# A change to a kernel

A Trainium2 kernel in raw Bass. Each change is traced through the code before it is run; then its result is given, and at the end why.

## The inputs

From the reference program:

~~~python
D_MODEL = 1024
BATCH = 1
SEQ = 256
DEPTH = 1
EPS = 1e-6
GRID_W = 64
D_MIX = D_MODEL
GLA_HEADS = 4
GLA_DK = 64
GLA_DV = 128
GLA_KEY_WIDTH = GLA_HEADS * GLA_DK
GLA_WIDTH = GLA_HEADS * GLA_DV
GLA_GATE_RANK = 16
GLA_GATE_NORM = 16.0
GLA_CHUNK = 64
ATT_HEADS = 8
ATT_KV_HEADS = 2
ATT_HEAD_DIM = 64
ATT_WIDTH = ATT_HEADS * ATT_HEAD_DIM
ATT_KV_WIDTH = ATT_KV_HEADS * ATT_HEAD_DIM
Q_BLOCK = 128
ROPE_THETA = 10000.0
N_GROUPS = 8
EXPERTS_PER_GROUP = 8
N_EXPERTS = N_GROUPS * EXPERTS_PER_GROUP
TOP_K = 2
D_EXPERT = 512
MOE_BLOCK = 128
IN_SIZES = (GLA_KEY_WIDTH, GLA_KEY_WIDTH, GLA_WIDTH, GLA_WIDTH,
            GLA_GATE_RANK, GLA_GATE_RANK,
            ATT_WIDTH, ATT_KV_WIDTH, ATT_KV_WIDTH)
D_IN = 2336
N_MEM = 256
NORM_EPS = 1e-6
NEG_INF = -1e30
MIX_WIDTH = D_MODEL
MOBA_WIDTH = MIX_WIDTH // 2
RET_WIDTH = MIX_WIDTH - MOBA_WIDTH
MOBA_HEAD_DIM = 64
MOBA_HEADS = MOBA_WIDTH // MOBA_HEAD_DIM
MOBA_BLOCK = 256
MOBA_TOPK = 3
MOBA_Q_BLOCK = 32
def setup_inputs(seed=0):
    out = dict(first_inputs(seed))
    for name, value in second_inputs(seed + 1).items():
        if name != "x":
            out[name + "_2"] = value
    return out
def setup_inputs(seed=0):
    import zlib
    import numpy as np
    out = dict(_drawn_inputs(seed))
    spreads = {}
    factors = {'gla_up_fwd_bias': 2.936,
     'gla_out_gain': 3.78,
     'q_norm_gain': 2.859,
     'k_norm_gain': 2.768,
     'b_group': 4.863,
     'b_expert': 5.897,
     'att_out_gain': 4.025,
     'norm2_gain': 2.816}
    for name, (base, spread) in spreads.items():
        noise = np.random.default_rng([zlib.crc32(name.encode()), seed]).standard_normal(out[name].shape)
        drawn = base * np.exp(spread * noise) if base else spread * noise
        out[name] = __import__('jax').numpy.asarray(drawn.astype(out[name].dtype))
    for name, factor in factors.items():
        out[name] = (out[name] * factor).astype(out[name].dtype)
    return out
~~~

## The kernel

This version passes the check below. Parts that the changes do not touch are left out, as marked.

~~~python
from contextlib import ExitStack
import numpy as np
import concourse.bass as bass
from concourse import mybir
F32 = mybir.dt.float32
I32 = mybir.dt.int32
ALU = mybir.AluOpType
ACT = mybir.ActivationFunctionType
AX = mybir.AxisListType
P = 128
SEQ, D = 256, 1024
TT = SEQ // P
KD = D // P
EPS = 1e-6
GLA_H, GLA_DK, GLA_DV, GLA_CHUNK, GLA_RANK = 4, 64, 128, 64, 16
GATE_NORM = 16.0
GQA_H, GQA_KV, HD = 8, 2, 64
NG, EPG, NE, F_EXP = 8, 8, 64, 512
D_IN = 2336
C_GQ, C_GK, C_GV, C_GG, C_Z, C_AQ, C_AK, C_AV = 0, 256, 512, 1024, 1536, 1568, 2080, 2208
D_IN2 = 3072
# ... lines 22 to 29 stand in the diff
D_FF = 2816
KF = D_FF // P
GU_COLS = 256
# ... lines 33 to 35 left out
RING, SLOT = 6, 4096
TOK = 32
BATCH = 4
NB = NE // BATCH
MAX_ROUNDS = SEQ // TOK
# ... lines 41 to 48 stand in the diff
def shape_constants():
    f = np.float32
    i = np.arange(P)
    s, t = i[:, None], i[None, :]
    same = (s // GLA_CHUNK) == (t // GLA_CHUNK)
    half = GLA_CHUNK // 2
    fwd = same & (s <= t)
    bwd = same & (s >= t)
    ref_f = same & (s % GLA_CHUNK <= half - 1)
    ref_b = same & (s % GLA_CHUNK >= half)
# ... lines 59 to 73 stand in the diff
    ang = np.concatenate([(pos // 64).astype(f)[:, None] * inv, (pos % 64).astype(f)[:, None] * inv], -1).astype(f)
    cos, sin = np.cos(ang).astype(f), np.sin(ang).astype(f)
    by_tile = lambda a: a.reshape(TT, P, -1).transpose(1, 0, 2).reshape(P, -1)
    cols["gqa_cos"] = by_tile(np.repeat(cos, 2, axis=1))
    cols["gqa_sin"] = by_tile(sin)
    cols["gqa_nsin"] = by_tile(-sin)
    at, n = {}, 0
    for name, a in cols.items():
        at[name] = (n, n + a.shape[1])
        n += a.shape[1]
    c1 = np.concatenate([np.asarray(a, f) for a in cols.values()], 1)
# ... lines 85 to 104 left out
    mask = np.concatenate([fwd, fwd, bwd, bwd], 1).astype(np.int32)
    return c1, at, c2, at2, mask
def build(nc, t_in, consts, out):
    c1_at, c2_at = consts["c1_at"], consts["c2_at"]
    with ExitStack() as ctx:
        def sb(name, cols, dt=F32):
            return ctx.enter_context(nc.sbuf_tensor(name, [P, cols], dt))
# ... lines 112 to 137 left out
        def S(name):
            name = counted.get(name, (name,))[0]
            if name not in sems:
                sems[name] = ctx.enter_context(nc.semaphore(name))
            return sems[name]
        def at(name, value):
            _, base, stride = counted.get(name, (name, 0, 1))
            return S(name), base + stride * value
        ring = sb("ring", RING * SLOT)
        x = sb("x", TT * D).rearrange("p (t d) -> p t d", t=TT)
        xn = sb("xn", TT * D).rearrange("p (t d) -> p t d", t=TT)
        xT_ = sb("xT", KD * SEQ)
        xT = xT_.rearrange("p (k s) -> p k s", k=KD)
        mix_ = sb("mix", TT * D)
        mix = mix_.rearrange("p (t d) -> p t d", t=TT)
        big = sb("big", 6144)
# ... lines 154 to 160 stand in the diff
        stat = sb("stat", 128)
        rounds_i = sb("rounds_i", 1, I32)
        def C1(name, lo=0, hi=None):
            a, b = c1_at[name]
            return c1[:, a + lo:(b if hi is None else a + hi)]
# ... lines 166 to 168 left out
        ident = C1("ident")
        bank = [ctx.enter_context(nc.psum_tensor(f"bank{i}", [P, 512], F32)) for i in range(8)]
# ... lines 171 to 173 left out
        def slot(g):
            return ring[:, (g % RING) * SLOT:(g % RING + 1) * SLOT]
        proj = big[:, 0:TT * D_IN].rearrange("p (t c) -> p t c", t=TT)
# ... lines 177 to 185 left out
        gla_sg = aux[:, 3072:4096].rearrange("p (t c) -> p t c", t=TT)
        scratch = slot(SCRATCH)
        scores = scratch[:, 0:2048].rearrange("p (h c) -> p h c", h=GLA_H)
# ... lines 189 to 203 left out
        o_att = scratch[:, 3072:4096].rearrange("p (t c) -> p t c", t=TT)
# ... lines 205 to 207 left out
        cut_at = [0]
        def cut(n):
            cut_at[0] += n
# ... lines 211 to 221 stand in the diff
        slots_now = cut(TOK)
        rounds_f = cut(8)
        sel = cut(2 * P).rearrange("p (t s) -> p t s", t=TT)
        sel_gate = cut(2 * P).rearrange("p (t s) -> p t s", t=TT)
        sel_gateT = cut(2 * P)
        xg = cut(KD * P).rearrange("p (k s) -> p k s", k=KD)
# ... lines 228 to 235 stand in the diff
        c_v = aux[:, 0:2048].rearrange("p (t d) -> p t d", t=TT)
        mem = row_gain
# ... lines 238 to 243 stand in the diff
        post_scratch = slot(POST_SCRATCH)
        m_qT = post_scratch[:, 0:1024].rearrange("p (r s) -> p r s", r=4)
        m_kT = post_scratch[:, 1024:2048].rearrange("p (r s) -> p r s", r=4)
        m_probs = post_scratch[:, 2048:3072].rearrange("p (i c) -> p i c", i=2)
        m_probsT = post_scratch[:, 3072:3584]
        r_qT = aux[:, 2048:2560].rearrange("p (r s) -> p r s", r=2)
        r_kT = aux[:, 2560:3072].rearrange("p (r s) -> p r s", r=2)
        probs2 = aux[:, 3072:3584].rearrange("p (i c) -> p i c", i=2)
        probsT2 = aux[:, 3584:4096].rearrange("p (i c) -> p i c", i=2)
        r_scores = aux[:, 6144:7680].rearrange("p (h c) -> p h c", h=RET_H)
# ... lines 254 to 259 left out
        ffT = big[:, 0:KF * SEQ].rearrange("p (k s) -> p k s", k=KF)
        down_T = 2 * [aux[:, 0:3072], aux[:, 3072:6144]] + [aux[:, 0:3072], aux[:, 6144:7680]]
        down_S = [post_scratch[:, 1024 * n:1024 * (n + 1)] for n in range(4)] + [c2[:, 0:1024], c2[:, 1024:1536]]
        down_p1 = c2[:, 1536:2048]
        down_V, down_Q, down_R = row_gain[:, 1, 0:512], row_gain[:, 1, 512:1024], big[:, 5632:6144]
# ... lines 265 to 267 left out
        x_rows = t_in["x"][0].rearrange("(t p) d -> p t d", p=P)
        mem_rows = t_in["mem_2"][0].rearrange("(t p) d -> p t d", p=P)
        out_rows = out[0].rearrange("(t p) d -> p t d", p=P)
# ... lines 271 to 277 stand in the diff
            post.append((chunks(w)[:, :, c:c + 512], lambda s: s.rearrange("p (k c) -> p k c", k=KD), signal, value))
        for u, c in enumerate(IN2_UNITS):
            cols_unit(t_in["w_in_2"][0], c, "in2_mm", 2 * u + 2)
        for u in range(2):
            cols_unit(t_in["w_out_2"][0], 512 * u, "out2_mm", TT + u + 1)
        for u in range(2):
            cols_unit(t_in["w_cq_2"][0], 512 * u, "cq_mm", 2 * u + 2)
        for u in range(2):
            cols_unit(t_in["w_co_2"][0], 512 * u, "co_mm", TT + u + 1)
        for u in range(N_GU):
            w = t_in["w_gate_up_2"][0]
# ... lines 289 to 294 left out
        def down_parts(n):
# ... lines 296 to 298 left out
            rows = [down_S[n][:, P * h * i:P * h * (i + 1)].rearrange("p (k s) -> p k s", k=h) for i in range(4)]
# ... lines 300 to 307 left out
        def _(sp):
            for t in range(TT):
                sp.dma_start(x[:, t, :], x_rows[:, t, :]).then_inc(S(f"x_in{t}"), 16)
            for g, (c, n) in enumerate(IN_UNITS):
                src = chunks(t_in["w_in"][0])[:, :, c:c + n]
                dst = slot(g)[:, 0:KD * n].rearrange("p (k c) -> p k c", k=KD)
                if g == 0:
                    sp.dma_start(dst[:, 0:4, :], src[:, 0:4, :]).then_inc(S("w1_first"), 16)
                    sp.dma_start(dst[:, 4:8, :], src[:, 4:8, :]).then_inc(S("w1_in0"), 16)
                else:
# ... lines 318 to 324 stand in the diff
                part, _ = MOE_UNITS[u]
                w = t_in["w_" + part][0, expert].rearrange("e (p k) c -> p (e k c)", p=P)
                sp.dma_start(slot(PRE_UNITS + u), w).then_inc(S(f"moe_in{u % RING}"), 16)
            def moe_slot_free(u, done):
                part, q = MOE_UNITS[u - RING]
                n = done + q + 1 if u >= RING else done - BATCH + q + 1
# ... lines 331 to 337 stand in the diff
                    sp.wait_ge(*at("mix_n", TT))
# ... lines 339 to 352 stand in the diff
                    moe_load(u, experts_of(b, u))
                for u in range(RING):
                    moe_slot_free(u, b * BATCH + BATCH)
                    moe_load(u, experts_of(b + 1, u))
            for u in range(RING, 2 * RING):
                moe_slot_free(u, (NB - 1) * BATCH)
                moe_load(u, experts_of(NB - 1, u))
            sp.wait_ge(*at("rounds_ready", 1))
            rounds = sp.value_load(rounds_i[0:1, 0:1], min_val=1, max_val=MAX_ROUNDS)
            with sp.If(rounds > 1):
                with sp.Fori(1, rounds) as c, sp.Fori(0, NB) as b:
# ... lines 364 to 366 left out
            for u, (src, view, signal, value) in enumerate(post):
                if u < POST_RING:
                    part, q = MOE_UNITS[RING + (POST_SLOTS[u] - G2) % RING]
                    sp.wait_ge(S("moe_d" if part == "down" else "moe_gu"), rounds * NE + (q + 2 - BATCH))
                else:
                    sp.wait_ge(*at(post[u - POST_RING][2], post[u - POST_RING][3]))
                dst = view(post_slot(u))
                if isinstance(src, tuple):
                    for w in range(2):
                        sp.dma_start(dst[:, :, w, :], src[w]).then_inc(S(f"w2_in{u % POST_RING}"), 16)
                else:
                    h = src.shape[1] // 2
                    sp.dma_start(dst[:, 0:h, :], src[:, 0:h, :]).then_inc(S(f"w2_in{u % POST_RING}"), 16)
                    sp.dma_start(dst[:, h:, :], src[:, h:, :]).then_inc(S(f"w2_in{u % POST_RING}"), 16)
            for t in range(TT):
                sp.wait_ge(*at("ffn_x", t + 1))
                sp.dma_start(out_rows[:, t, :], x[:, t, :]).then_inc(S("stored"), 16)
            sp.wait_ge(*at("stored", 16 * TT))
        @block.gpsimd
        def _(pool):
            def load(dst, src, name):
                pool.dma_start(dst, src).then_inc(S(name), 16)
# ... lines 389 to 411 left out
            for t in range(TT):
                rstd_tile("n1", t, 0)
# ... lines 414 to 420 stand in the diff
            for t in range(TT):
                rstd_tile("mm", t, 36)
# ... lines 423 to 427 left out
            load(row_gain[:, 1, :], t_in["final_gain"].rearrange("(o d) -> o d", o=1).to_broadcast([P, D]), "finalgain_in")
            rstd_tile("att", 0, 2, 512)
            for t in range(TT):
                rstd("gla", GLA_H, GLA_DV, 8 + GLA_H * t, t + 1)
            rstd_tile("att", 1, 2, 512)
# ... lines 433 to 466 left out
        def _(pe):
            def transposes(name, src, t, b0=None):
                if b0 is None:
                    pe.wait_ge(*at(f"{name}_n", t + 1))
                    b0 = 4 + 2 * t
                for k in range(KD):
                    i = pe.transpose(bank[b0 + k // 4][:, (k % 4) * P:(k % 4 + 1) * P],
                                     src[:, t, k * P:(k + 1) * P], ident)
                i.then_inc(S(f"{name}_tp"), 1)
# ... lines 476 to 478 left out
            def product(name, lhsT, u, t, w, n=512, third=None):
                for k in range(KD):
                    if k == 3 and third:
                        third()
                    i = pe.matmul(bank[(2 * u + t) % 4][:, 0:n], lhsT[:, k, t * P:(t + 1) * P], w[:, k, :],
                                  start=(k == 0), stop=(k == KD - 1))
                i.then_inc(S(f"{name}_mm"), 1)
# ... lines 486 to 505 left out
            def attention(pe, name, units, qk, v_of, dv, pr, prT, key_tiles, score_banks, lag, before_third=None):
                NSB, NPR = len(score_banks), pr.shape[1]
# ... lines 508 to 543 left out
            def in_products():
                for u, (c, n) in enumerate(IN_UNITS):
                    w = slot(u)[:, 0:KD * n].rearrange("p (k c) -> p k c", k=KD)
                    pe.wait_ge(*at("w1_first" if u == 0 else f"w1_in{u}", 16))
                    for lo, t in (((0, 0), (0, 1), (4, 0), (4, 1)) if u == 0 else ((0, 0), (0, 1))):
                        if u > 0:
                            pe.wait_ge(*at(f"in_ev{t}", u))
# ... lines 551 to 554 left out
                        for k in range(lo, lo + 4 if u == 0 else KD):
                            i = pe.matmul(bank[t][:, 0:n], xT[:, k, t * P:(t + 1) * P], w[:, k, :], start=(k == 0),
                                          stop=(k == KD - 1))
                            if k == KD - 1:
                                i.then_inc(S("in_mm"), 1)
                            yield
            def key_products():
# ... lines 562 to 578 stand in the diff
                            yield
            in_steps, key_steps = in_products(), key_products()
            def project(n):
                for _ in range(n):
                    next(in_steps)
            def keys(n):
                for _ in range(n):
                    next(key_steps)
            pe.wait_ge(*at("c1_in", 16))
            for t in range(TT):
                pe.wait_ge(*at(f"x_in{t}", 16))
                transposes("n1", x, t, 4 + 2 * t)
                if t == 0:
                    pe.wait_ge(*at("firstgain_in", 16))
                    pe.transpose(bank[3][:, 0:KD], gain_rows[0:KD, :], ident[0:KD, 0:KD]).then_inc(S("colgain_tp"), 1)
            project(24)
            for t in range(TT):
                pe.wait_ge(*at(f"in_ev{t}", 1))
# ... lines 597 to 600 left out
            pe.transpose(bank[7][:, 0:7 * KD], gain_rows, ident[0:7 * KD, 0:7 * KD]).then_inc(S("colgain_tp"), 1)
# ... lines 602 to 636 left out
            for t in range(TT):
                pe.wait_ge(*at(f"in_ev{t}", 3))
# ... lines 639 to 687 left out
            def gla_scores(r):
                pe.wait_ge(*at("gla_qk", 3 + r))
                for odd in range(2):
                    if r == 0:
                        pe.wait_ge(*at("rest_exp", odd + 1))
                    else:
                        pe.wait_ge(*at("gla_masked", odd + 1))
# ... lines 695 to 703 left out
            def gla_chunk_kv(di):
                pe.wait_ge(*at("key_rest", di + 1))
                if di == 0:
                    pe.wait_ge(*at("gla_masked", GLA_H))
                    for t in range(TT):
                        pe.wait_ge(*at(f"in_ev{t}", 4))
# ... lines 710 to 744 left out
            for n in range(10):
# ... lines 746 to 755 left out
                if n == 3:
                    gla_scores(1)
                if n in (4, 5):
# ... lines 759 to 776 stand in the diff
            transposes("n2", x, 0, 4)
            product("out", xT, 1, 1, slot(OUT_G[1]).rearrange("p (k c) -> p k c", k=KD))
            keys(4)
# ... lines 780 to 802 left out
            rounds = pe.value_load(rounds_i[0:1, 0:1], min_val=1, max_val=MAX_ROUNDS)
            with pe.Fori(0, rounds) as c, pe.Fori(0, NB) as b:
                it = c * NB + b
                def arrive(part, q):
                    u = MOE_UNITS.index((part, q))
                    pe.wait_ge(*at(f"moe_in{u % RING}", it * 32 + 16 * (u // RING + 1)))
                def hidden(part, q, dst, signal):
                    arrive(part, q)
                    w = slot(PRE_UNITS + MOE_UNITS.index((part, q))).rearrange("p (k c) -> p k c", k=KD)
                    for k in range(KD):
                        for j in range(4):
                            i = pe.matmul(dst[TOK * j:TOK * (j + 1), 0:P], xg[:, k, TOK * q:TOK * (q + 1)],
                                          w[:, k, j * P:(j + 1) * P], start=(k == 0), stop=(k == KD - 1),
# ... lines 816 to 834 stand in the diff
                    for k in range(4):
                        for m in range(4):
                            i = pe.matmul(bank[6 + q % 2][TOK * m:TOK * (m + 1), 0:SEQ],
# ... lines 838 to 863 left out
                for n in range(4):
                    t, half = n // 2, n % 2
# ... lines 866 to 875 left out
            def out_linear(name, T, g, next_T):
                for t in range(TT):
                    wait_T(T, t)
                    for u in range(2):
                        if t == 0:
                            post_wait(pe, g + u)
                        product(name, xT, u, t, unit_of(g + u),
                                third=(lambda: transposes(next_T, xn, 0)) if (t, u) == (1, 1) else None)
# ... lines 884 to 886 left out
            for t in range(TT):
                pe.wait_ge(S("moe_xadd"), rounds * (4 * NB) + 1 + 2 * t)
                transposes("pm", x, t, 4 + 2 * t)
            def in2_products():
                for u in range(6):
                    post_wait(pe, u)
                    w = unit_of(u)
                    for t in range(TT):
# ... lines 895 to 898 left out
                        for k in range(KD):
                            i = pe.matmul(bank[t][:, :], xT[:, k, t * P:(t + 1) * P], w[:, k, :], start=(k == 0),
# ... lines 901 to 903 left out
                            yield
            in2_steps = in2_products()
# ... lines 906 to 912 stand in the diff
                    for t in range(TT):
                        i = pe.transpose(bank[2 + 2 * w + r // 2][:, (r % 2) * SEQ + t * P:(r % 2) * SEQ + (t + 1) * P],
                                         proj2[:, t, c0 + r * P:c0 + (r + 1) * P], ident)
                    if r % 2 == 1:
                        i.then_inc(S("m_tp"), 1)
            project2(6)
# ... lines 919 to 997 left out
            for t in range(TT):
                wait_T("mix2", t)
                for u in range(2):
                    if t == 0:
                        post_wait(pe, 6 + u)
                    if (t, u) == (0, 1):
                        transposes("mix2", mix, 1)
                    product("out2", xT, u, t, unit_of(6 + u), third=(lambda: transposes("pc", xn, 0)) if (t, u) == (1, 1) else None)
            emptied("out2", 2)
            for t in range(TT):
                wait_T("pc", t)
                for u in range(2):
                    if t == 0:
                        post_wait(pe, 8 + u)
                    linear_T("cq", 8 + u, xT, 2 * u, slice(t * P, (t + 1) * P),
# ... lines 1013 to 1018 stand in the diff
                      lambda t: TT, (2, 3), 1)
            for t in range(TT):
                transposes("cmix", mix, t)
# ... lines 1022 to 1072 left out
        def _(act):
            A = nc.scalar.activation
# ... lines 1075 to 1083 left out
            def square(name, src, col, junk, t):
                A(junk[:, t, :], src[:, t, :], ACT.Square, accum_out=stat[:, col + t:col + t + 1]
                  ).then_inc(S(f"{name}_ss"), 1)
            def evac_T(name, gain=None, dst=xT, tiles=range(TT), b0=(4, 6)):
                for t in tiles:
                    act.wait_ge(*at(f"{name}_tp", t + 1))
                    src = bank[b0[t]]
                    if gain is None:
                        i = A(dst[:, 0:4, t * P:(t + 1) * P], src[:, :].rearrange("p (k s) -> p k s", k=4), ACT.Copy)
                    else:
                        for k in range(4):
                            i = A(dst[:, k, t * P:(t + 1) * P], src[:, k * P:(k + 1) * P], ACT.Copy,
                                  scale=col_gain[:, gain, k:k + 1])
                    i.then_inc(S(f"{name}_Ta"), 1)
            def softmax(name, units, pr, key_tiles, score_banks, tile0_out=None):
                heads, NSB, NPR = units // TT, len(score_banks), pr.shape[1]
                for n in range(units):
# ... lines 1101 to 1106 left out
                    src = bank[score_banks[n % NSB]][:, 0:w] if name != "moba" else pr[:, n % NPR, 0:w]
# ... lines 1108 to 1111 left out
            act.dma_start(c1[:, 0:P + 32], consts["c1"][:, 0:P + 32]).then_inc(S("c1_in"), 16)
# ... lines 1113 to 1116 left out
            squares("n1", x, 0, mix, lambda t: act.wait_ge(*at(f"x_in{t}", 16)))
            act.wait_ge(*at("colgain", 1))
            evac_T("n1", 0)
            act.dma_start(c1[:, P + 32:], consts["c1"][:, P + 32:]).then_inc(S("c1_rest"), 16)
            act.wait_ge(*at("n1_rstd", 1))
            def in_evac(u):
                c, n = IN_UNITS[u]
                act.wait_ge(*at("in_mm", 2 * u + 1))
                A(proj[:, 0, c:c + n], bank[0][:, 0:n], ACT.Copy, scale=stat[:, 0:1]).then_inc(S("in_ev0"), 1)
            in_evac(0)
            squares("mm", mem, 36, mem_junk, lambda t: act.wait_ge(*at(f"mem_in{t}", 16)))
# ... lines 1128 to 1141 left out
            for t in range(TT):
                A(gate_tmp[:, 0, t, :], gate_tmp[:, 1, t, :], ACT.Ln, bias=1.0).then_inc(S("gate_ln"), 1)
# ... lines 1144 to 1161 left out
            def gqa_exp(n):
# ... lines 1163 to 1165 left out
                for j, h in enumerate(GQA_PAIRS[n % 4]):
                    c = 8 * (n // 4) + h
                    i = A(probs[:, n % 2, j * SEQ:(j + 1) * SEQ], bank[2 + n % 2][:, j * SEQ:(j + 1) * SEQ], ACT.Exp,
                          bias=negmax[:, c:c + 1], accum_out=esum[:, c:c + 1])
                i.then_inc(S("gqa_exp"), 1)
            def gla_copies(t):
                act.wait_ge(*at("gla_o", t + 1))
                for odd in range(2):
                    src = bank[6 + odd][:, 0:2 * P].rearrange("p (r d) -> p r d", r=2)
                    for dst, f, name in ((o_gla[:, t, :], ACT.Copy, "gla_oc"), (gate_tmp[:, 1, t, :], ACT.Square, "gla_sq")):
# ... lines 1176 to 1203 stand in the diff
                evac_T("n2", 5, tiles=(t,), b0=(4, 4))
                act.wait_ge(*at("n2_rstd", t + 1))
                A(xn[:, t, :].rearrange("p (k q) -> p q k", k=KD), x[:, t, :].rearrange("p (q k) -> p q k", k=KD), ACT.Copy,
                  scale=stat[:, 4 + t:5 + t]).then_inc(S("n2_n"), 1)
            act.wait_ge(*at("route_d", 1))
# ... lines 1209 to 1215 stand in the diff
            rounds = act.value_load(rounds_i[0:1, 0:1], min_val=1, max_val=MAX_ROUNDS)
            with act.Fori(0, rounds) as c, act.Fori(0, NB) as b:
                it = c * NB + b
                act.wait_ge(*at("moe_xg_mm", it * 2 + 1))
                for k in range(4):
                    i = A(xg[:, k, :], bank[2][:, k * P:(k + 1) * P], ACT.Copy, scale=moe_gain[:, k:k + 1])
                i.then_inc(S("moe_xg_a"), 1)
                act.wait_ge(*at("moe_selT_tp", it + 1))
                A(sel_gateT, bank[5][:, 0:SEQ], ACT.Copy).then_inc(S("moe_selT"), 1)
                for q in range(BATCH):
                    act.wait_ge(*at("moe_g", it * BATCH + q + 1))
                    A(eg[:, q % 2, :], bank[q % 2][:, 0:P], ACT.Silu).then_inc(S("moe_e"), 1)
                    if q == BATCH - 1:
# ... lines 1229 to 1234 stand in the diff
                        i = A(y_batch[TOK * q:TOK * (q + 1), SEQ * m:SEQ * (m + 1)],
                              bank[6 + q % 2][TOK * m:TOK * (m + 1), 0:SEQ], ACT.Copy)
                    i.then_inc(S("moe_y_a"), 1)
            for t in range(TT):
                act.wait_ge(S("moe_xadd"), rounds * (4 * NB) + 1 + 2 * t)
                square("fin", x, 6, mix, t)
                evac_T("pm", 1, tiles=(t,))
            def evac_even(name, n, dst_of, bank_of, scale=1.0):
                for u in range(n):
                    act.wait_ge(*at(f"{name}_mm", 2 * u + 1))
                    A(dst_of(u), bank_of(u), ACT.Copy, scale=scale).then_inc(S(f"{name}_ev0"), 1)
            def two_chunks(dst, j):
                return dst[:, 2 * j:2 * j + 2, :].rearrange("p k s -> p (k s)")
            squares("pm", x, 38, mix, lambda t: act.wait_ge(*at("x_final", t + 1)))
            def in2_evac(u):
# ... lines 1250 to 1254 left out
                A(proj2[:, 0, IN2_UNITS[u]:IN2_UNITS[u] + 512], bank[0][:, :], ACT.Copy, scale=in2_scale[:, 0:1]).then_inc(S("in2_ev0"), 1)
            def moba_exp(n):
# ... lines 1257 to 1259 left out
                for j, h in enumerate(heads):
                    c = MOBA_H * t + h
                    p = m_probs[:, n % 2, j * w:(j + 1) * w]
# ... lines 1263 to 1268 stand in the diff
                A(two_chunks(m_qT, r), bank[2 + r][:, :], ACT.Copy, scale=HD ** -0.5).then_inc(S("m_T"), 1)
            in2_evac(2)
            moba_exp(0)
# ... lines 1272 to 1277 left out
            A(two_chunks(r_qT, 0), bank[6][:, :], ACT.Copy).then_inc(S("r_T"), 1)
            in2_evac(5)
            for t in range(TT):
                act.wait_ge(*at("ret_o", t + 1))
                A(r_square[:, t, :], bank[6 + t][:, :], ACT.Square).then_inc(S("ret_sq"), 1)
                A(ret_o[:, t, :], bank[6 + t][:, :], ACT.Copy).then_inc(S("ret_oc"), 1)
            act.wait_ge(*at("rope", 2))
            def gate(t):
                act.wait_ge(*at(f"in2_ev{t}", 6))
                A(ret_g[:, t, :], proj2[:, t, C_RG:C_RG + 512], ACT.Silu).then_inc(S("rg_silu"), 1)
# ... lines 1288 to 1291 left out
            def y_half(name, t):
                for u in range(2):
                    act.wait_ge(*at(f"{name}_mm", 2 * u + t + 1 if name == "down" else 2 * t + u + 1))
                    A(y[:, t, 512 * u:512 * (u + 1)], bank_y(name, u, t)[:, :], ACT.Copy).then_inc(S(f"{name}_ev{t}"), 1)
# ... lines 1296 to 1312 left out
            for j in range(KF):
# ... lines 1314 to 1316 left out
                A(ff_e[:, j % 4, :], bank[j % 4][:, 0:SEQ], ACT.Silu).then_inc(S("ff_silu"), 1)
            act.wait_ge(*at("down_fin", 1))
            A(down_p1, DOWN_BANK["P1"][:, :], ACT.Copy).then_inc(S("down_p1"), 1)
# ... lines 1320 to 1322 left out
        def _(dve):
# ... lines 1324 to 1338 left out
            def evac_T(name, gain=None, dst=xT, tiles=range(TT), b0=(4, 6)):
                for t in tiles:
                    dve.wait_ge(*at(f"{name}_tp", t + 1))
                    src = bank[b0[t] + 1]
                    if gain is None:
                        i = V.tensor_copy(dst[:, 4:8, t * P:(t + 1) * P], src[:, :].rearrange("p (k s) -> p k s", k=4))
                    else:
                        i = V.tensor_tensor(dst[:, 4:8, t * P:(t + 1) * P], src[:, :].rearrange("p (k s) -> p k s", k=4),
                                            col_gain[:, gain, 4:8].unsqueeze(2).to_broadcast([P, 4, P]), ALU.mult)
                    i.then_inc(S(f"{name}_Tv"), 1)
# ... lines 1349 to 1419 left out
            def gla_keys(i4):
# ... lines 1421 to 1427 left out
                V.tensor_tensor(decay_exp[:, i4, :, 0, :], decay_exp[:, i4, :, 0, :], q, ALU.mult)
                V.tensor_tensor(decay_exp[:, i4, :, 1, :], decay_exp[:, i4, :, 1, :], q, ALU.mult)
# ... lines 1430 to 1436 stand in the diff
                    ch = n if di == 0 else 3 - n
                    for i4 in (2 * di, 2 * di + 1):
# ... lines 1439 to 1458 left out
            def gqa_output(t):
                dve.wait_ge(*at("gqa_pv", 4 * (t + 1)))
                link(V.reciprocal(ersum[:, 8 * t:8 * t + 8], esum[:, 8 * t:8 * t + 8]))
                V.tensor_tensor(o_att[:, t, :].rearrange("p (h d) -> p h d", d=HD),
                                bank[5][:, :].rearrange("p (h d) -> p h d", d=HD),
                                ersum[:, 8 * t:8 * t + 8].unsqueeze(2).to_broadcast([P, 8, HD]), ALU.mult
                                ).then_inc(S("att_o"), 1)
            def gla_squares_sum(t):
                dve.wait_ge(*at("gla_sq", 2 * (t + 1)))
                V.tensor_reduce(stat[:, 8 + 4 * t:12 + 4 * t], gate_tmp[:, 1, t, :].rearrange("p (h d) -> p h d", h=GLA_H),
                                AX.X, ALU.add).then_inc(S("gla_ss"), 1)
            def gla_norm(t):
                dve.wait_ge(*at("gla_rstd", t + 1))
                og = o_gla[:, t, :].rearrange("p (h d) -> p h d", h=GLA_H)
                link(V.tensor_tensor(og, og, stat[:, 8 + 4 * t:12 + 4 * t].unsqueeze(2).to_broadcast([P, GLA_H, GLA_DV]), ALU.mult))
                link(V.tensor_tensor(og, og, gla_gain.unsqueeze(1).to_broadcast([P, GLA_H, GLA_DV]), ALU.mult))
            def mix_tile(t):
                dve.wait_ge(*at("att_rstd", t + 1))
                V.scalar_tensor_tensor(mix[:, t, 512:1024], o_att[:, t, :], stat[:, 2 + t:3 + t], att_gain, ALU.mult, ALU.mult)
                dve.wait_ge(*at("gg_silu", t + 1))
                V.tensor_tensor(mix[:, t, 0:512], o_gla[:, t, :], gla_sg[:, t, :], ALU.mult).then_inc(S("mix_n"), 1)
# ... lines 1480 to 1494 left out
            dve.wait_ge(*at("mask_in", 16))
# ... lines 1496 to 1508 left out
            gqa_output(0)
            gqa_max(6)
            gqa_PT(5)
            gla_states(1)
            gqa_max(7)
# ... lines 1514 to 1529 stand in the diff
                V.tensor_tensor(xs, xs, bank[(2 * u + t) % 4][:, :], ALU.add).then_inc(S(f"{name}_ev{t}"), 1)
            add_out("out", 0, 0)
            add_out("out", 0, 1)
            add_out("out", 1, 0)
            evac_T("n2", 5, tiles=(0,), b0=(4, 4))
            add_out("out", 1, 1)
            evac_T("n2", 5, tiles=(1,), b0=(4, 4))
# ... lines 1537 to 1552 left out
            V.tensor_tensor(rg[0], lg, over(rs[0], NG), ALU.subtract).then_inc(S("route_d"), 1)
# ... lines 1554 to 1565 left out
            spread(picked, r8[5]).then_inc(S("picked"), 1)
            V.tensor_tensor(rs[5], rs[2], rs[1], ALU.subtract).then_inc(S("route_d"), 1)
# ... lines 1568 to 1577 left out
            link(V.tensor_scalar(rounds_f[0:1, 0:7], C1("rounds")[0:1, :], rs[3][0:1, 0:1], 1.0, ALU.is_lt, ALU.add,
                                 accum_out=rounds_f[0:1, 7:8]))
# ... lines 1580 to 1587 left out
            link(V.tensor_copy(slots_now, C1("slot")))
# ... lines 1589 to 1592 left out
            V.memset(stat[:, 124:125], 0.0).then_inc(S("moe_v_ev"), 1)
            dve.wait_ge(*at("moegain_in", 16))
            dve.wait_ge(*at("rounds_ready", 1))
            rounds = dve.value_load(rounds_i[0:1, 0:1], min_val=1, max_val=MAX_ROUNDS)
            with dve.Fori(0, rounds) as c:
                with dve.Fori(0, NB) as b:
# ... lines 1599 to 1632 left out
                    for n in range(4):
                        t, half = n // 2, n % 2
# ... lines 1635 to 1639 left out
            dve.wait_ge(*at("moe_xadd", rounds * (4 * NB) + 3))
# ... lines 1641 to 1745 left out
            for t in range(TT):
# ... lines 1747 to 1750 left out
                V.tensor_tensor(mix[:, t, 512:1024], ret_o[:, t, :], ret_g[:, t, :], ALU.mult).then_inc(S("mix2_n"), 1)
# ... lines 1752 to 1839 left out
def kernel(**inputs):
# ... lines 1841 to 1843 left out
    arrays, t_in = {}, {}
    def dram(name, a):
        arrays[name] = a
        return nc.dram_tensor(name, a.shape, mybir.dt.from_np(a.dtype), kind="ExternalInput").ap()
    for name in _INS:
        t_in[name] = dram(f"in_{name}_dram", np.ascontiguousarray(inputs[name]))
    c1, c1_at, c2, c2_at, mask = shape_constants()
    consts = {"c1": dram("const_1", c1), "c2": dram("const_2", c2), "mask": dram("const_mask", mask),
# ... lines 1852 to 1856 left out
~~~

## The check

Each version is built for the chip and then run in the instruction-level simulator with its race detector on. The run must end, and the outputs must be finite and agree with the reference within bounds. A version can fail by a data race, a semaphore race, a deadlock, NaN or inf, wrong values, a read of memory that it has not written, or a refusal by the build. The simulator fills memory that was never written with NaN and refuses most reads of bytes that still belong to an earlier tile. The race detector takes semaphore waits and drains, with what follows from them, as order. Queue order serves between TensorE's matmuls and transposes, except in the row-tile case below; on another engine it does not order a compute instruction's write after an earlier compute instruction's read, whatever the distance. It also counts as data races, when nothing orders them, two engines on one PSUM bank and 32-partition quadrant, reads included; two matmuls from different row tiles of one tiling mode into one bank and quadrant; and two Pool instructions in which different Q7 cores both read or both write the same 16 partitions, the cores being counted from each operand's start partition. A wait on an engine's compute instruction covers its earlier compute instructions. Most reads of SBUF or PSUM bytes last written under another tensor's name are refused, padding included.

## Change 1, to the kernel above

~~~diff
--- before.py
+++ after.py
@@ -22,8 +22,8 @@
 C_MQ, C_MK, C_MV, C_RQ, C_RK, C_RV, C_RG = 0, 512, 1024, 1536, 1792, 2048, 2560
 IN2_UNITS = [C_MQ, C_MK, C_MV, C_RQ, C_RV, C_RG]
 MOBA_GROUPS = [(0, (0, 2, 4, 6)), (0, (1, 3, 5, 7)), (1, (0, 2)), (1, (1, 3)), (1, (4, 6)), (1, (5, 7))]
-POST_SLOTS = (4, 5, 0, 1, 2)
-POST_SCRATCH = 3
+POST_SLOTS = (3, 4, 5, 0, 1)
+POST_SCRATCH = 2
 POST_RING = len(POST_SLOTS)
 MOBA_H, RET_H, RET_DK, RET_DV = 8, 4, 64, 128
 CROSS_H, CROSS_D = 4, 256
@@ -41,8 +41,9 @@
 NEG = -1e30
 IN_UNITS = [(C, min(512, D_IN - C)) for C in (1536, 2048, 0, 512, 1024)]
 SCRATCH = 5
-CK_G, OUT_G = (6, 9), (7, 8)
-PRE_UNITS = 10
+CK_G, OUT_G = 6, (7, 8)
+PRE_UNITS = 9
+PREFETCH = (0, 1, 2, 4, 5, 3)
 GQA_PAIRS = [(0, 2), (1, 3), (4, 6), (5, 7)]
 MOE_UNITS = [(part, q) for q in range(BATCH) for part in ("gate", "up", "down")]
 assert len(MOE_UNITS) == 2 * RING
@@ -59,15 +60,15 @@
     cols = {
         "ident": np.eye(P, dtype=f),
         "neghalf": np.full((P, 32), -0.5),
-        "cum_f": np.concatenate([fwd.astype(f) - ref_f, fwd], 1),
-        "cum_b": np.concatenate([bwd.astype(f) - ref_b, bwd], 1),
-        "rest_f": same & (s > t),
-        "rest_b": same & (s < t),
         "before": s < t,
         "ones": np.ones((P, P)),
         "rank8": np.tile(NG - np.arange(NG), (P, 1)),
         "slot": np.tile(np.arange(TOK), (P, 1)),
         "rounds": np.tile(TOK * np.arange(1, MAX_ROUNDS), (P, 1)),
+        "cum_f": np.concatenate([fwd.astype(f) - ref_f, fwd], 1),
+        "cum_b": np.concatenate([bwd.astype(f) - ref_b, bwd], 1),
+        "rest_f": same & (s > t),
+        "rest_b": same & (s < t),
     }
     pos = np.arange(SEQ)
     inv = (f(10000.0) ** (-np.arange(0, 32, 2, dtype=f) / f(32))).astype(f)
@@ -154,7 +155,8 @@
         aux = sb("aux", 7680)
         c1 = sb("c1", consts["c1"].shape[1])
         c2 = sb("c2", KD * SEQ)
-        gla_mask = sb("gla_mask", 4 * P, I32)
+        mask_ = sb("gla_mask", 4 * P)
+        gla_mask = mask_[:, :].bitcast(I32)
         row_gain = sb("row_gain", 2 * D).rearrange("p (r d) -> p r d", r=2)
         col_gain = sb("col_gain", 7 * KD).rearrange("p (r k) -> p r k", r=7)
         moe_gain = sb("moe_gain", KD)[:, :]
@@ -211,11 +213,16 @@
             return big[:, cut_at[0] - n:cut_at[0]]
         w_route = aux[:, 6144:6144 + KD * 72].rearrange("p (k e) -> p k e", k=KD)
         b_route = aux[:, 6720:6792]
-        logits = cut(2 * 72).rearrange("p (t e) -> p t e", t=TT)
-        rt = [cut(128).rearrange("p (t e) -> p t e", t=TT) for _ in range(3)]
-        r8 = [cut(16).rearrange("p (t e) -> p t e", t=TT) for _ in range(6)]
-        rg = [cut(16).rearrange("p (t e) -> p t e", t=TT) for _ in range(4)]
-        rs = [cut(TT) for _ in range(12)]
+        y_batch = cut(D)
+        temps_at = [0]
+        def temp(n):
+            temps_at[0] += n
+            return y_batch[:, temps_at[0] - n:temps_at[0]]
+        logits = temp(2 * 72).rearrange("p (t e) -> p t e", t=TT)
+        rt = [temp(128).rearrange("p (t e) -> p t e", t=TT) for _ in range(3)]
+        r8 = [temp(16).rearrange("p (t e) -> p t e", t=TT) for _ in range(6)]
+        rg = [temp(16).rearrange("p (t e) -> p t e", t=TT) for _ in range(4)]
+        rs = [temp(TT) for _ in range(12)]
         picked = cut(2 * NE).rearrange("p (t e) -> p t e", t=TT)
         gate_of = cut(2 * NE).rearrange("p (t e) -> p t e", t=TT)
         place = cut(2 * NE).rearrange("p (t e) -> p t e", t=TT)
@@ -228,8 +235,8 @@
         eg = cut(2 * P).rearrange("p (i c) -> p i c", i=2)
         hx = cut(2 * P).rearrange("p (i j f) -> p i j f", i=2, j=4)
         hT = cut(2 * P).rearrange("p (i c) -> p i c", i=2)
-        y_batch = cut(D)
-        assert cut_at[0] <= 5120
+        key_rows = big[:, cut_at[0]:cut_at[0] + 2 * 512]
+        assert cut_at[0] + 2 * 512 <= 5120
         proj2 = big[:, :].rearrange("p (t c) -> p t c", t=TT)
         xn_flat = xn[:, :, :].rearrange("p t d -> p (t d)")
         c_kT = aux[:, 4096:6144].rearrange("p (k s) -> p k s", k=KD)
@@ -238,6 +245,11 @@
         cv_weights = [aux[:, k * D:(k + 1) * D] for k in range(4)] + [xT_[:, 0:D], xT_[:, D:2 * D], mix_[:, 0:D], mix_[:, D:2 * D]]
         moe_v = [aux[:, 6144:7168], big[:, 5120:6144]]
         CV_COLS = D // NB
+        CK_COLS = 512 // NB
+        dead = c1_at["cum_f"][0]
+        ck_weights = [w[:, 512 * i:512 * (i + 1)] for w, n in ((row_gain[:, 0, :], 2), (c1[:, dead:dead + 1024], 2), (key_rows, 2),
+                                                               (mask_, 1), (aux[:, 7168:7680], 1)) for i in range(n)]
+        moe_k = aux[:, 5120:6144].rearrange("p (t c) -> p t c", t=TT)
         in2_scale = stat[:, 112:114]
         mem_junk = aux[:, 1024:3072].rearrange("p (t d) -> p t d", t=TT)
         memT = c2[:, :].rearrange("p (k s) -> p k s", k=KD)
@@ -271,7 +283,7 @@
         def chunks(w):
             return w.rearrange("(k p) c -> p k c", p=P)
         slot_read = {0: ("in_mm", 2), 1: ("in_mm", 4), 2: ("in_mm", 6), 3: ("in_mm", 8), 4: ("in_mm", 10),
-                     6: ("ck_mm", 2), 7: ("out_mm", TT + 1), 8: ("out_mm", TT + 2), 9: ("ck_mm", 4)}
+                     6: ("ck_mm", 2), 7: ("out_mm", TT + 1), 8: ("out_mm", TT + 2)}
         G2 = PRE_UNITS + len(MOE_UNITS)
         post = []
         def cols_unit(w, c, signal, value):
@@ -318,7 +330,7 @@
                     sp.dma_start(dst, src).then_inc(S(f"w1_in{g}"), 16)
             for g in range(RING, PRE_UNITS):
                 sp.wait_ge(*at(*slot_read[g - RING]))
-                w, u = (t_in["w_out"], OUT_G.index(g)) if g in OUT_G else (t_in["w_ckv_2"], CK_G.index(g))
+                w, u = (t_in["w_out"], OUT_G.index(g)) if g in OUT_G else (t_in["w_ckv_2"], 0)
                 sp.dma_start(slot(g).rearrange("p (k c) -> p k c", k=KD), chunks(w[0])[:, :, 512 * u:512 * (u + 1)]
                              ).then_inc(S(f"w1_in{g % RING}"), 16)
             def moe_load(u, expert):
@@ -331,7 +343,10 @@
                 sp.wait_ge(*at({"gate": "moe_g", "up": "moe_gu", "down": "moe_d"}[part], n))
             def experts_of(b, u):
                 return bass.ds(b * BATCH + MOE_UNITS[u][1], 1)
-            for u in range(RING):
+            rows = chunks(t_in["w_ckv_2"][0])
+            def resident(dst, src):
+                sp.dma_start(dst, src).then_inc(S("cvw_in"), 16)
+            for u in PREFETCH:
                 if PRE_UNITS + u - RING == SCRATCH:
                     sp.wait_ge(*at("gla_o", TT))
                     sp.wait_ge(*at("gqa_pv", len(GQA_PAIRS) * TT))
@@ -339,14 +354,18 @@
                 else:
                     sp.wait_ge(*at(*slot_read[PRE_UNITS + u - RING]))
                 moe_load(u, bass.ds(MOE_UNITS[u][1], 1))
-                rows = chunks(t_in["w_ckv_2"][0])[:, :, D:2 * D]
-                if u == 1:
-                    sp.dma_start(aux[:, 0:4 * D].rearrange("p (k c) -> p k c", k=4), rows[:, 0:4, :]).then_inc(S("cvw_in"), 16)
-                if u == 4:
+                if PRE_UNITS + u - RING == SCRATCH:
+                    resident(aux[:, 0:4 * D].rearrange("p (k c) -> p k c", k=4), rows[:, 0:4, D:2 * D])
+                    k = 0
+                    for w in (row_gain[:, 0, :], c1[:, dead:dead + 1024], key_rows, mask_[:, :], aux[:, 7168:7680]):
+                        n = w.shape[1] // 512
+                        resident(w.rearrange("p (k c) -> p k c", k=n), rows[:, k:k + n, 512:D])
+                        k += n
+                if u == PREFETCH[-2]:
                     sp.wait_ge(*at("route_mm", TT))
                     sp.wait_ge(*at("n2_n", TT))
-                    sp.dma_start(xT_[:, :].rearrange("p (k c) -> p k c", k=2), rows[:, 4:6, :]).then_inc(S("cvw_in"), 16)
-                    sp.dma_start(mix_[:, :].rearrange("p (k c) -> p k c", k=2), rows[:, 6:8, :]).then_inc(S("cvw_in"), 16)
+                    resident(xT_[:, :].rearrange("p (k c) -> p k c", k=2), rows[:, 4:6, D:2 * D])
+                    resident(mix_[:, :].rearrange("p (k c) -> p k c", k=2), rows[:, 6:8, D:2 * D])
             with sp.Fori(0, NB - 1) as b:
                 for u in range(RING, 2 * RING):
                     moe_slot_free(u, b * BATCH)
@@ -414,7 +433,7 @@
             pool.wait_ge(*at("w1_in0", 16))
             for t in range(TT):
                 load(mem[:, t, :], mem_rows[:, t, :], f"mem_in{t}")
-            load(gla_mask[:, :], consts["mask"], "mask_in")
+            load(gla_mask, consts["mask"], "mask_in")
             load(gla_gain, t_in["gla_out_gain"][0:1, :].to_broadcast([P, GLA_DV]), "glagain_in")
             load(att_gain, t_in["att_out_gain"][0:1, :].to_broadcast([P, 512]), "attgain_in")
             load(moe_gain, t_in["norm2_gain"][0].rearrange("(p k) -> p k", p=P), "moegain_in")
@@ -562,17 +581,13 @@
                 for t in range(TT):
                     wait_T("mm", t)
                 pe.wait_ge(*at("gla_sq", 2 * TT))
-                for j in range(4):
-                    g = CK_G[j // 2]
-                    if j % 2 == 0:
-                        pe.wait_ge(*at(f"w1_in{g % RING}", 32))
-                    if j >= 2:
-                        pe.wait_ge(*at("ck_ev", j - 1))
-                    w = slot(g).rearrange("p (k c) -> p k c", k=KD)
+                pe.wait_ge(*at(f"w1_in{CK_G % RING}", 32))
+                w = slot(CK_G).rearrange("p (k c) -> p k c", k=KD)
+                for j in range(2):
                     for m in range(2):
                         for k in range(KD):
-                            i = pe.matmul(bank[6 + j % 2][:, m * SEQ:(m + 1) * SEQ],
-                                          w[:, k, (2 * (j % 2) + m) * P:(2 * (j % 2) + m + 1) * P], memT[:, k, :],
+                            i = pe.matmul(bank[6 + j][:, m * SEQ:(m + 1) * SEQ],
+                                          w[:, k, (2 * j + m) * P:(2 * j + m + 1) * P], memT[:, k, :],
                                           start=(k == 0), stop=(k == KD - 1))
                             if (m, k) == (1, KD - 1):
                                 i.then_inc(S("ck_mm"), 1)
@@ -759,18 +774,17 @@
                     gla_chunk_kv(n - 4)
                 if n in (6, 7):
                     gla_out(n - 6)
-                if n >= 8:
-                    keys(8)
-            pe.wait_ge(*at("mix_n", 1))
-            transposes("mix", mix, 0, 2)
-            keys(10)
-            pe.wait_ge(*at("mix_n", 2))
-            transposes("mix", mix, 1, 4)
-            keys(10)
+                if n == 8:
+                    pe.wait_ge(*at("mix_n", 1))
+                    transposes("mix", mix, 0, 2)
+            keys(4)
             wait_T("mix", 0)
+            def second_tile():
+                pe.wait_ge(*at("mix_n", 2))
+                transposes("mix", mix, 1, 4)
             for u in range(2):
                 pe.wait_ge(*at(f"w1_in{OUT_G[u] % RING}", 32))
-                product("out", xT, u, 0, slot(OUT_G[u]).rearrange("p (k c) -> p k c", k=KD))
+                product("out", xT, u, 0, slot(OUT_G[u]).rearrange("p (k c) -> p k c", k=KD), third=second_tile if u == 1 else None)
             wait_T("mix", 1)
             product("out", xT, 0, 1, slot(OUT_G[0]).rearrange("p (k c) -> p k c", k=KD))
             pe.wait_ge(*at("out_ev0", 2))
@@ -816,19 +830,23 @@
                                           tile_position=(0, TOK * j))
                     i.then_inc(S(signal), 1)
                 def memory_values():
-                    pe.wait_ge(*at("cvw_in", 48))
+                    pe.wait_ge(*at("cvw_in", 128))
                     pe.wait_ge(*at("moe_v_ev", it + 1))
                     for t in range(TT):
                         for k in range(KD):
                             i = pe.matmul(bank[4][:, t * CV_COLS:(t + 1) * CV_COLS], memT[:, k, t * P:(t + 1) * P],
                                           cv_weights[k][:, bass.ds(b * CV_COLS, CV_COLS)], start=(k == 0), stop=(k == KD - 1))
+                    for t in range(TT):
+                        for k in range(KD):
+                            i = pe.matmul(bank[4][:, SEQ + t * CK_COLS:SEQ + (t + 1) * CK_COLS], memT[:, k, t * P:(t + 1) * P],
+                                          ck_weights[k][:, bass.ds(b * CK_COLS, CK_COLS)], start=(k == 0), stop=(k == KD - 1))
                     i.then_inc(S("moe_v"), 1)
                 def down(q):
                     arrive("down", q)
                     w = slot(PRE_UNITS + MOE_UNITS.index(("down", q))).rearrange("p (k c) -> p k c", k=4)
                     pe.wait_ge(*at("moe_hT", it * BATCH + q + 1))
                     if q == 0:
-                        pe.wait_ge(*at("ck_ev", 4))
+                        pe.wait_ge(*at("ck_ev", 2))
                     if q >= 2:
                         pe.wait_ge(*at("moe_y_a", it * BATCH + q - 1))
                         pe.wait_ge(*at("moe_y_v", it * BATCH + q - 1))
@@ -906,7 +924,15 @@
             def project2(n):
                 for _ in range(n):
                     next(in2_steps)
-            project2(38)
+            project2(16)
+            pe.wait_ge(S("moe_v_ev"), rounds * NB + 1)
+            for half in range(2):
+                for j in range(2):
+                    for t in range(TT):
+                        i = pe.transpose(bank[6 + half][:, j * SEQ + t * P:j * SEQ + (t + 1) * P],
+                                         moe_k[:, t, (2 * half + j) * P:(2 * half + j + 1) * P], ident)
+            i.then_inc(S("k_tp"), 1)
+            project2(22)
             pe.wait_ge(*at("rope", 1))
             for w, c0 in enumerate((C_MQ, C_MK)):
                 for r in range(4):
@@ -1013,6 +1039,7 @@
                              (lambda: transposes("pc", xn, 1)) if (t, u) == (0, 1) else None)
             emptied("cq", 2)
             pe.wait_ge(*at("cv_ev", TT))
+            pe.wait_ge(*at("ck_ev", 4))
             attention(pe, "cross", 8, lambda h, t: [(c_qT[:, 2 * h + m, t * P:(t + 1) * P], c_kT[:, 2 * h + m, :])
                                                     for m in range(2)],
                       lambda h, t, k: c_v[:, k, h * CROSS_D:(h + 1) * CROSS_D], CROSS_D, probs2, probsT2,
@@ -1176,28 +1203,29 @@
                         A(dst.rearrange("p (r o d) -> p r o d", r=2, o=2)[:, :, odd, :], src, f).then_inc(S(name), 1)
             def att_squares(t):
                 act.wait_ge(*at("att_o", t + 1))
-                square("att", o_att, 2, mem_junk[:, :, 0:512], t)
+                square("att", o_att, 2, mix[:, :, 0:512] if t == 0 else mem_junk[:, :, 0:512], t)
             gqa_exp(0)
             in_evac(3)
             for n in range(1, 6):
                 gqa_exp(n)
             in_evac(4)
+            def silu_gate(t):
+                act.wait_ge(*at(f"in_ev{t}", 5))
+                A(gla_sg[:, t, :], proj[:, t, C_GG:C_GG + 512], ACT.Silu).then_inc(S("gg_silu"), 1)
+            def keys(j):
+                act.wait_ge(*at("ck_mm", j + 1))
+                A(c_kT[:, 2 * j:2 * j + 2, :].rearrange("p k s -> p (k s)"), bank[6 + j][:, :], ACT.Copy
+                  ).then_inc(S("ck_ev"), 1)
             gqa_exp(6)
+            att_squares(0)
             gla_copies(0)
             gqa_exp(7)
+            silu_gate(0)
             gla_copies(1)
-            att_squares(0)
-            for t in range(TT):
-                act.wait_ge(*at(f"in_ev{t}", 5))
-                A(gla_sg[:, t, :], proj[:, t, C_GG:C_GG + 512], ACT.Silu).then_inc(S("gg_silu"), 1)
+            evac_T("mix", tiles=(0,), b0=(2, 4))
+            silu_gate(1)
             att_squares(1)
-            def keys(j):
-                act.wait_ge(*at("ck_mm", j + 1))
-                A(c_kT[:, 2 * j:2 * j + 2, :].rearrange("p k s -> p (k s)"), bank[6 + j % 2][:, :], ACT.Copy
-                  ).then_inc(S("ck_ev"), 1)
-            keys(0)
-            evac_T("mix", b0=(2, 4))
-            keys(1)
+            evac_T("mix", tiles=(1,), b0=(2, 4))
             for t in range(TT):
                 act.wait_ge(*at(f"out_ev{t}", 2))
                 square("n2", x, 4, mix, t)
@@ -1209,7 +1237,7 @@
             A(rg[1], rg[0], ACT.Exp).then_inc(S("route_e"), 1)
             act.wait_ge(*at("route_d", 2))
             A(rs[6], rs[5], ACT.Exp).then_inc(S("route_e"), 1)
-            for j in range(2, 4):
+            for j in range(2):
                 keys(j)
             act.wait_ge(*at("moegain_in", 16))
             act.wait_ge(*at("rounds_ready", 1))
@@ -1229,6 +1257,8 @@
                         act.wait_ge(*at("moe_v", it + 1))
                         for t in range(TT):
                             i = A(moe_v[t][:, bass.ds(b * CV_COLS, CV_COLS)], bank[4][:, t * CV_COLS:(t + 1) * CV_COLS], ACT.Copy)
+                        i = A(moe_k[:, :, bass.ds(b * CK_COLS, CK_COLS)],
+                              bank[4][:, SEQ:SEQ + TT * CK_COLS].rearrange("p (t c) -> p t c", t=TT), ACT.Copy)
                         i.then_inc(S("moe_v_ev"), 1)
                     act.wait_ge(*at("moe_d", it * BATCH + q + 1))
                     for m in range(2):
@@ -1263,6 +1293,10 @@
                     i = A(p, p, ACT.Exp, bias=negmax[:, c:c + 1], accum_out=esum[:, c:c + 1])
                 i.then_inc(S("moba_exp"), 1)
             in2_evac(0)
+            for half in range(2):
+                act.wait_ge(*at("k_tp", 1))
+                A(c_kT[:, 4 + 2 * half:6 + 2 * half, :].rearrange("p k s -> p (k s)"), bank[6 + half][:, :], ACT.Copy
+                  ).then_inc(S("ck_ev"), 1)
             in2_evac(1)
             for r in range(2):
                 act.wait_ge(*at("m_tp", r + 1))
@@ -1430,7 +1464,7 @@
                 V.tensor_tensor(key_exp[:, i4, :, :], key_exp[:, i4, :, :], k, ALU.mult).then_inc(S("gla_qk"), 1)
             def gla_mask_scores(h):
                 dve.wait_ge(*at("gla_sc", h + 1))
-                V.copy_predicated(scores[:, h, :], gla_mask[:, :], bank[6 + h % 2][:, :]).then_inc(S("gla_masked"), 1)
+                V.copy_predicated(scores[:, h, :], gla_mask, bank[6 + h % 2][:, :]).then_inc(S("gla_masked"), 1)
             def gla_states(di):
                 dve.wait_ge(*at("gla_kv", di + 1))
                 for n in range(3):
@@ -1514,16 +1548,17 @@
             gqa_PT(6)
             dve.wait_ge(*at("glagain_in", 16))
             gla_squares_sum(0)
+            gla_norm(0)
+            dve.wait_ge(*at("attgain_in", 16))
+            mix_tile(0)
             gqa_PT(7)
-            gla_norm(0)
+            gla_squares_sum(1)
             in_evac(4)
-            dve.wait_ge(*at("attgain_in", 16))
-            gla_squares_sum(1)
-            mix_tile(0)
+            evac_T("mix", tiles=(0,), b0=(2, 4))
+            gqa_output(1)
             gla_norm(1)
-            gqa_output(1)
             mix_tile(1)
-            evac_T("mix", b0=(2, 4))
+            evac_T("mix", tiles=(1,), b0=(2, 4))
             def add_out(name, t, u):
                 xs = x[:, t, 512 * u:512 * (u + 1)]
                 dve.wait_ge(*at(f"{name}_mm", 2 * t + u + 1))
~~~

### Trace

1. The diff, in order.
 - `POST_SLOTS`, `POST_SCRATCH`: ring slots after the MoE.
 - `CK_G`, `PRE_UNITS = 9`, `PREFETCH`: one fewer unit before the MoE, with a new load order.
 - `cols`: the cum and rest constants move behind `rounds`.
 - `mask_` becomes F32 with an I32 bitcast.
 - `y_batch` is cut first and the routing temps lie inside it; `key_rows` is new in `big`.
 - `ck_weights`, `moe_k`: resident key weights, and projected keys in aux 5120:6144.
 - SP: `slot_read`, the prefetch loop, `cvw_in` loads.
 - PE: key products halved, mix transposes moved, `memory_values` extended in bank 4, `k_tp` transposes in banks 6 and 7, a `ck_ev` wait.
 - ACT and DVE: reordered attention tail, `moe_k` copy, two late `c_kT` copies.

2. Ring. G2 = 9 + 12 = 21, and 21 % 6 = 3. `RING + (POST_SLOTS[u] - G2) % RING` gives units 6, 7, 8, 9, 10 for slots 3, 4, 5, 0, 1. Slot 2 held unit 11 (down, q = 3), so it is the scratch. Prefetch unit u enters the slot of old unit 3 + u: u = 0 waits `in_mm` 8, u = 1 `in_mm` 10, u = 2 the SCRATCH branch, u = 4 `out_mm` 3, u = 5 `out_mm` 4, u = 3 `ck_mm` 2. Every previous reader has its wait, and the six loads use six different `moe_in` semaphores.

3. Can SP's order deadlock? u = 5 then waits `route_mm` and `n2_n`, and u = 3 waits `ck_mm` 2. Routing and keys do not need MoE weights, and SP has already loaded slots 6 to 8 when it gets there. No cycle.

4. Does the key generator run out? It yields per matmul: 2 × 2 × 8 = 32 steps, formerly 64. The former printed calls are 8 + 8 + 10 + 10 + 4 = 40, leaving 24 for the unprinted part if all were consumed. The new printed calls are 4 + 4; with the same 24 that makes exactly 32.

5. `cvw_in`: one aux load, five key loads, two for xT and mix: 8 × 16 = 128, matching the wait. The key widths in 512s are 2 + 2 + 2 + 1 + 1 = 8, in the order of `ck_weights`.

6. Width of the dead c1 span: 256 + 256 + 128 + 128 = 768, then `gqa_cos` 128, `gqa_sin` 64, `gqa_nsin` 64: exactly 1024. `ident`, `before`, `ones`, `slot`, `rounds` lie in front. The span ends with the tensor, and the names are those of GLA and GQA. `neghalf` stays at P, so the first split load keeps its content.

7. `big`: y_batch 1024, three 128s → 1408, 32 + 8 → 1448, 768 → 2216, xg 1024 → 3240, eg, hx, hT → 4008. `key_rows` is 4008:5032, below the assert's 5120 and `moe_v[1]`. Temps: 144 + 384 + 96 + 64 + 24 = 712 of 1024. Does y_batch overwrite live temps? Its writers wait `moe_d`, behind `moe_hT`, which follows the routing code. The printed loop reads no temp; its left-out DVE lines cannot be checked.

8. Resident destinations against old readers. The loads follow `gla_o` 2, `gqa_pv` 8 and `mix_n` 2. These cover proj's printed readers, the mask, the GLA constants and gla_sg (through `mix_n`). The occupants of aux 7168:7680 before that are left out. `mask_` is written and read under one tensor name, and the bitcast keeps 4-byte elements.

9. Attention tail, by hand. ACT: exp 6, att square 0, copies 0, exp 7, silu 0, copies 1, evac mix 0, silu 1, att square 1, evac mix 1. DVE: sum 0, norm 0, mix 0, PT 7, sum 1, in_evac 4, evac 0, output 1, norm 1, mix 1, evac 1. PE reaches `mix_n` 1 at n = 8; this needs `gla_o` 1 (n = 6), `att_rstd` 1 and `gg_silu` 1 (after exp 7). None needs a later PE instruction. silu 1 needs DVE's `in_evac(4)`, which precedes DVE's own evac 0. Pool's order att 0, gla 0, gla 1, att 1 suits both. No cycle.

10. Do the n = 8 transposes hit live scores in banks 2 and 3? `mix_n` 1 follows `gg_silu` 1, after `gqa_exp(7)` on ACT, and DVE's `gqa_max(7)` comes earlier. Tile 1 into banks 4 and 5: PT 7 and `gqa_output(1)` precede `mix_n` 2. Both are ordered.

11. `third=second_tile` runs within the accumulation for u = 1, t = 0 in bank 2, and transposes into banks 4 and 5. The Trainium skill's PSUM page puts the clearing by a first matmul in its own bank only, so bank 2's sum survives. The wait for `mix_n` 2 there depends on `gqa_pv` and `mix_tp` 1, both issued before. xT tile 1 is written at columns 128:256 while the product reads 0:128.

12. att square 0 now writes junk into mix tile 0, columns 0:512. `mix_tile(0)` writes them after `att_rstd` 1, so it is ordered behind. silu 0 writes aux 3072:3584 before `gla_o` 2; what GLA keeps there is left out.

13. `memory_values`. CV_COLS = 64 fills bank 4 columns 0:128; CK_COLS = 32 fills 256:320. All groups are sequential on PE, each with its own start, so an earlier finished group loses bits but not data. ACT reads after `moe_v`; the next pass waits `moe_v_ev` it + 1. For b = 0, 7, 15 the key columns start at 0, 224, 480, ending at 512. Further rounds rewrite equal values.

14. Late transposes. `project2(16)` is unit 0 for both tiles. Its t = 1 matmuls read xT tile 1, whose pm transposes sat in banks 6 and 7; the waits at that point are left out. `moe_v_ev` rounds × 16 + 1 covers the last copy. 16 + 22 = 38 keeps the count. Is c_kT overwritten over unread `moe_k`, the same bytes 5120:6144? `k_tp` rises after the last of all eight transposes, and ACT copies only then. Chunk 4 + 2·half + j matches columns (2·half + j)·128.

15. Later reuse of banks 6 and 7: the copies sit between `in2_evac(0)` and `in2_evac(1)`. Step 32 of the in2 products reuses bank 0 after `in2_evac(1)`, so reaching step 38 implies that the copies are done, if the left-out wait there is the usual `in2_ev`. `ck_ev` totals 2 + 2 = 4, as cross attention asks; down asks 2 for banks 6 and 7, reached by `keys(0)` and `keys(1)` before ACT's loop.

16. Weighing: the counts and waits close. The riskiest new access is the in-place copy from banks 6 and 7 over `moe_k`, closed by `i.then_inc(S("k_tp"), 1)` after the last transpose. The remaining risk lies in aliases on left-out lines. The forecast is a pass.

Verdict before the run: it passes the check (chance of passing: 80 in 100).

### Result

The version passed the check. It also gave the right result on a Trainium2 chip.

## Why change 1 passed

A near version failed with a data race:

~~~text
RaceCondition: Single-core race (core 0)
READ(aux) without proper synchronization with prior op WRITE(aux) which is Activation instruction #70, but this READ is only synchronized with Activation instructions through #66.
Prior Instruction I-2884 : ACT Activation wait:S[att_o]>=1 out=[dt.float32@aux_set+1024:[[7680, 128], [1, 512]], dt.float32@stat_set+2:[[128, 128], [1, 1]]] in=[dt.float32@ring_set+23552:[[24576, 128], [1, 512]], 0, 1, 0] func=ActivationFunctionType.Square  update:S[all_ss]++1
[cut]
~~~

From that version to this one:

~~~diff
--- before.py
+++ after.py
@@ -1204,5 +1204,5 @@
             def att_squares(t):
                 act.wait_ge(*at("att_o", t + 1))
-                square("att", o_att, 2, mem_junk[:, :, 0:512], t)
+                square("att", o_att, 2, mix[:, :, 0:512] if t == 0 else mem_junk[:, :, 0:512], t)
             gqa_exp(0)
             in_evac(3)
~~~

The tightest place is the attention square for tile 0. The change moves `att_squares(0)` ahead of `gla_copies(0)`, so ACT runs it after `att_o` 1 but before any `gla_o` wait. Its full-width output is junk; only the `accum_out` sum matters. The passing line sends it to `mix[:, :, 0:512] if t == 0`. Those bytes are next written by `mix_tile(0)` on DVE, which first waits `att_rstd` 1, a value derived from this square's sum.

The near version kept `mem_junk[:, :, 0:512]` for both tiles. The message names exactly that write: `aux_set+1024`, 512 columns, reading `ring_set+23552`, which is 5 × 4096 + 3072, `o_att` tile 0. A later read of aux was ordered only through Activation #66, and the write is #70. The reader's name is cut, and the printed aliases do not show who holds those columns then; likely it is a GLA operand read, since the `gla_o` waits are what the move left behind.

Before the change the same write stood after `gla_copies(1)`, behind `gla_o` 2. Tile 1's square still stands there, so it may keep `mem_junk`.

The rule comes from the check: semaphore waits and what follows from them count as order. The chip run of the passing version gave the right result; the near version on a chip is not run.

The trace in hindsight. Step 12 decided it: it found the junk now in mix tile 0 and the `att_rstd` wait before `mix_tile(0)`. It did not say what aux 1024:1536 would have met at the earlier position, and step 16 ranked the `moe_k` copy as riskiest instead.

Step 15's "Step 32 of the in2 products reuses bank 0" holds when the steps are counted from 0: each unit takes 2 × 8 = 16 steps, bank 0 and then bank 1, so unit 2 opens in bank 0 at the 33rd step, after `in2_evac(1)`. The 38th step lies beyond it.

Steps 4, 7, 8, 12, 14 and 15 rested partly on left-out lines. The pass settles, for the simulator, the open aux occupants, the 24 unprinted key steps and the waits around banks 6 and 7.

To carry over. When an instruction that writes a throwaway output is moved earlier on its queue, list the waits it used to stand behind and check that its junk buffer is free at the new position.
